# A change to a kernel

A Trainium2 kernel in Tile for eight cores. Each change is traced through the code before it is run; then its result is given, and at the end why.

## The inputs

From the reference program:

~~~python
D_MODEL = 1024
BATCH = 1
SEQ = 512
DEPTH = 1
CONV_DIM = 512
CONV_WIDTH = 31
GLA_HEADS = 4
GLA_DK = 128
GLA_DV = 256
GLA_LOWRANK = 16
GLA_TAU = 16.0
GLA_CHUNK = 64
QK_DIM = GLA_HEADS * GLA_DK
V_DIM = GLA_HEADS * GLA_DV
N_BRANCH = 2
N_GROUPS = 4
EXPERTS_PER_GROUP = 8
N_EXPERTS = N_GROUPS * EXPERTS_PER_GROUP
TOP_K = 2
D_EXPERT = 512
EPS = 1e-6
N_MOD = 6
IN_SIZES = (2 * CONV_DIM, QK_DIM, QK_DIM, V_DIM, V_DIM, GLA_LOWRANK, N_BRANCH * D_MODEL)
IN_DIM = 2 * CONV_DIM + 2 * QK_DIM + 2 * V_DIM + GLA_LOWRANK + N_BRANCH * D_MODEL
kernel_name = "hybrid_conv_gla_hmoe_adaln_block"
_drawn_inputs = setup_float32
def setup_float32(seed: int = 0) -> dict:
    key = jax.random.key(0)
    ks = jax.random.split(key, 32)
    f32 = jnp.float32
    L, D = DEPTH, D_MODEL
    def nrm(k, shape, scale):
        return jax.random.normal(k, shape, f32) * scale
    def gain(k, shape):
        return 1.0 + 0.05 * jax.random.normal(k, shape, f32)
    return {
        "x": jax.random.normal(ks[0], (BATCH, SEQ, D), f32),
        "c": jax.random.normal(ks[1], (BATCH, D), f32),
        "w_ada": nrm(ks[2], (L, D, N_MOD * D), 0.5 * D ** -0.5),
        "b_ada": nrm(ks[3], (L, N_MOD * D), 0.02),
        "g_norm1": gain(ks[4], (L, D)),
        "w_in": nrm(ks[5], (L, D, IN_DIM), D ** -0.5),
        "w_dw": nrm(ks[6], (L, CONV_WIDTH, 1, CONV_DIM), CONV_WIDTH ** -0.5),
        "b_dw": nrm(ks[7], (L, CONV_DIM), 0.02),
        "g_conv_ln": gain(ks[8], (L, CONV_DIM)),
        "b_conv_ln": nrm(ks[9], (L, CONV_DIM), 0.02),
        "w_conv_pw": nrm(ks[10], (L, CONV_DIM, D), CONV_DIM ** -0.5),
        "b_conv_pw": nrm(ks[11], (L, D), 0.02),
        "w_a2": nrm(ks[12], (L, GLA_LOWRANK, QK_DIM), GLA_LOWRANK ** -0.5),
        "b_a2": nrm(ks[13], (L, QK_DIM), 0.02),
        "g_gla_norm": gain(ks[14], (L, V_DIM)),
        "w_gla_o": nrm(ks[15], (L, V_DIM, D), V_DIM ** -0.5),
        "w_out": nrm(ks[16], (L, D, D), D ** -0.5),
        "g_norm2": gain(ks[17], (L, D)),
        "w_router_g": nrm(ks[18], (L, D, N_GROUPS), D ** -0.5),
        "b_router_g": nrm(ks[19], (L, N_GROUPS), 0.01),
        "w_router_e": nrm(ks[20], (L, D, N_EXPERTS), D ** -0.5),
        "b_router_e": nrm(ks[21], (L, N_EXPERTS), 0.01),
        "w1": nrm(ks[22], (L, N_EXPERTS, D, D_EXPERT), D ** -0.5),
        "w3": nrm(ks[23], (L, N_EXPERTS, D, D_EXPERT), D ** -0.5),
        "w2": nrm(ks[24], (L, N_EXPERTS, D_EXPERT, D), D_EXPERT ** -0.5),
        "w_ada_f": nrm(ks[25], (D, 2 * D), 0.5 * D ** -0.5),
        "b_ada_f": nrm(ks[26], (2 * D,), 0.02),
        "g_final": gain(ks[27], (D,)),
    }
def setup_float32(seed=0):
    import zlib
    import numpy as np
    out = dict(_drawn_inputs(seed))
    spreads = {}
    factors = {'b_ada': 3.148,
     'g_norm1': 4.174,
     'b_dw': 8.0,
     'g_conv_ln': 6.823,
     'b_conv_ln': 23.778,
     'b_conv_pw': 23.677,
     'b_a2': 8.0,
     'g_gla_norm': 7.477,
     'g_norm2': 3.353,
     'b_router_g': 8.0,
     'b_router_e': 31.064}
    for name, (base, spread) in spreads.items():
        noise = np.random.default_rng([zlib.crc32(name.encode()), seed]).standard_normal(out[name].shape)
        drawn = base * np.exp(spread * noise) if base else spread * noise
        out[name] = __import__('jax').numpy.asarray(drawn.astype(out[name].dtype))
    for name, factor in factors.items():
        out[name] = (out[name] * factor).astype(out[name].dtype)
    return out
def setup_inputs():
    return {k: jnp.asarray(v).astype(jnp.bfloat16) for k, v in setup_float32(0).items()}
~~~

## The kernel

This version passes the check below. Parts that the changes do not touch are left out, as marked.

~~~python
import numpy as np
import concourse.bass as bass
import concourse.tile as tile
from concourse import mybir
F32, F16, BF = mybir.dt.float32, mybir.dt.float16, mybir.dt.bfloat16
AF = mybir.ActivationFunctionType
OP = mybir.AluOpType
G8 = [list(range(8))]
ALL = ("core_a", "core_b", "hbm")
D, S, CAP = 1024, 512, 64
EPS = 1e-6
def input_shard_spec():
# ... lines 13 to 30 left out
def _pack(cols, dt):
    off, parts, o = {}, [], 0
    for k, v in cols.items():
        off[k] = (o, v.shape[1])
        o += v.shape[1]
        parts.append(v)
    return np.concatenate(parts, 1).astype(dt), off
def _consts():
    i = np.arange(128)
    r, c = i[:, None], i[None, :]
    sel = np.zeros((128, 4))
    sel[np.arange(32), np.arange(32) % 4] = 1
    selv = np.zeros((128, 12))
    for p in range(96):
        j, g = p % 12 // 3, p % 3
        selv[p, 4 * g + j] = 1
    sst = np.zeros((128, 2))
    sst[np.arange(16), np.arange(16) % 2] = 1
    a = {
        "ident": np.eye(128),
        "triu": (r <= c) * (-1 / 16.0),
        "rev": (r > c) * (-1 / 16.0),
# ... lines 53 to 59 stand in the diff
        "pos": np.tile((np.arange(64)[:, None] < np.arange(64)[None, :]) * 1.0, (2, 2)),
        "iota": np.tile(np.arange(1, CAP + 1)[None, :], (128, 1)),
# ... lines 62 to 70 stand in the diff
    def __init__(self, eng, tc):
        self._e, self._tc = eng, tc
    def __getattr__(self, n):
        f = getattr(self._e, n)
        def g(*a, **k):
            r = f(*a, **k)
            if hasattr(r, "ins"):
                self._tc.keep_in_program_order(r)
            return r
        return g
def kernel(tc: tile.TileContext, ins: dict, outs: list) -> None:
    nc = tc.nc
    V, A, T, P, SP = (Pin(e, tc) for e in (nc.vector, nc.scalar, nc.tensor, nc.gpsimd, nc.sync))
    out = outs[0]
    (cA_, oA), (cB_, oB) = _consts()
    cAd = nc.inline_tensor(cA_, name="cAd")
    cBd = nc.inline_tensor(cB_, name="cBd")
    pid = nc.sync.partition_id()
    head = pid // 2
    oth = head * 4 + 1 - pid
    with (
        tc.sbuf_pool(name="sb", bufs=1) as sb,
        tc.psum_pool(name="ps", bufs=1) as pp,
        nc.allow_non_contiguous_dma(reason="small vectors and column slices"),
        nc.allow_low_precision(reason="fp16 operands"),
    ):
# ... lines 97 to 103 stand in the diff
        def ld(out_, in_, window=4):
            r_ = SP.dma_start(out=out_, in_=in_)
            if window and len(loads) >= window:
                tc.add_manual_dep(r_.ins, loads[-window].ins.name, mybir.DependencyInfo(mybir.DependencyClass.Sync, mybir.DependencyReason.DATA), reason="paced")
            loads.append(r_)
            return r_
        modr = t([32, 512], F32, "modr")
        modr2 = t([96, 512], F32, "modr2")
        lnr = t([16, 512], F16, "lnr")
        oga = t([128, 8, 512], F16, "oga")
        ogr = oga[:]
        yr = [oga[:, 4 * i:4 * i + 4].rearrange("p a (b f) -> p (a b) f", b=2).bitcast(BF) for i in range(2)]
        zall = t([128, 8, 512], F16, "zall")
        u2r = zall[:]
        fr = [zall[:, 4 * i:4 * i + 4].rearrange("p a (b f) -> p (a b) f", b=2).bitcast(BF) for i in range(2)]
        mTr = t([128, 8, 64], F16, "mTr")
        cbr = t([128, 8, 4], F32, "cbr")
        shared = [modr, modr2, lnr, oga, zall, mTr, cbr]
        cA = t(list(cA_.shape), F16, "cA")
        cB = t(list(cB_.shape), F32, "cB")
        kA = {k: cA[:, o:o + n] for k, (o, n) in oA.items()}
        kB = {k: cB[:, o:o + n] for k, (o, n) in oB.items()}
        ident, ones = kA["ident"], kA["ones"]
        x_sb = t([128, 4, 1024], BF, "x_sb", tag="w1_2")
        csb = t([128, 1], BF, "csb")
        wa1 = t([128, 2048], BF, "wa1", tag="w3_3")
        b16 = t([20, 512], BF, "b16")
# ... lines 131 to 147 stand in the diff
        wqk = t([128, 8, 256], BF, "wqk", tag="w2_1")
        wv = t([128, 8, 256], BF, "wv", tag="w3_1")
# ... lines 150 to 170 stand in the diff
        def gather(dst, src, pat):
            s = next(sems)
            inc = cc.remote_dma_broadcast_einops(dst, src, remote_sem=s, repeat=pat)
            cc.wait_inc(s, inc, acquire=[dst])
        def a2a(dst, src, pat):
# ... lines 176 to 189 stand in the diff
        V.tensor_scalar(out=ch[:], in0=csb[:], scalar1=0.5, scalar2=None, op0=OP.mult)
        ca = t([128, 1], F32, "ca")
        V.scalar_tensor_tensor(out=ca[:], in0=th[:], scalar=1.0, in1=ch[:], op0=OP.add, op1=OP.mult)
        ca32 = t([128, 32], F16, "ca32")
        V.tensor_copy(out=ca32[:], in_=ca[:].to_broadcast([128, 32]))
        ARS = AF.Abs_reciprocal_sqrt
        def mod_partial(wt, dst):
            pm = ps([128, 512], name="pm")
# ... lines 198 to 231 stand in the diff
            T.matmul(pmod[:, i, :], lhsT=b16[0:4, 128 * i:128 * i + 128], rhs=ident[0:4, 0:4], start=False, stop=True)
        A1 = t([128, 8], F32, "A1")
        sh1 = t([128, 8], F32, "sh1")
        pv = pmod.rearrange("p i j -> p j i")
# ... lines 236 to 247 stand in the diff
        wgo = t([128, 8, 128], BF, "wgo")
        xo = t([128, 512], BF, "xo")
        wr = t([128, 8, 36], BF, "wr")
        brr = t([1, 36], BF, "brr")
        wa2x = t([128, 4096], BF, "wa2x", tag="w2_3")
        waf = t([128, 2048], BF, "waf", tag="w3_2")
        wo = [t([128, 4, 1024], BF, f"wo{i}", tag=["w2_2", "w3_3"][i]) for i in range(2)]
        w1t = [t([128, 8, 512], BF, f"w1_{e}") for e in range(2)]
        w3t = [t([128, 8, 512], BF, "w3_0"), None]
        w2t = [None] * 4
        def ld1(tile_, w, e):
            src = ins[w][0, e].rearrange("(k p) f -> p k f", p=128)
            n = src.shape[1] // 4
            for j in range(4):
                ld(tile_[:, n * j:n * j + n], src[:, n * j:n * j + n])
        for j in range(4):
            ld(wa2x[:, 1024 * j:1024 * j + 1024], ins["w_ada"][0, :, 2048 + 1024 * j:3072 + 1024 * j])
        for j in range(2):
            ld(waf[:, 1024 * j:1024 * j + 1024], ins["w_ada_f"][:, 1024 * j:1024 * j + 1024])
        ld(b16[12:16, :], ins["b_ada_f"].rearrange("(k f) -> k f", f=512))
        ld(b16[16:18, :], ins["g_norm2"].rearrange("o (k f) -> (o k) f", f=512))
        ld(b16[18:20, :], ins["g_final"].rearrange("(k f) -> k f", f=512))
        ld(wpw[:], ins["w_conv_pw"][0].rearrange("(r p) f -> p r f", p=64))
        ld(wgo[:], ins["w_gla_o"][0].rearrange("(r p) f -> p r f", p=128))
        for i in range(2):
            for j in range(2):
                ld(wo[i][:, 2 * j:2 * j + 2], ins["w_out"][0, 512 * i + 256 * j:512 * i + 256 * j + 256, :].rearrange("(k p) f -> p k f", p=128))
        for hf in range(2):
            ld(xo[64 * hf:64 * hf + 64, :], ins["x"][0, bass.ds(pid * 64, 64), 512 * hf:512 * hf + 512])
        ld(wr[:, :, 0:4], ins["w_router_g"][0].rearrange("(k p) f -> p k f", p=128))
        ld(wr[:, :, 4:36], ins["w_router_e"][0].rearrange("(k p) f -> p k f", p=128))
        ld(brr[:, 0:4], ins["b_router_g"][:, :])
        ld(brr[:, 4:36], ins["b_router_e"][:, :])
# ... lines 281 to 283 left out
        w3t[1] = t([128, 8, 512], BF, "w3_1b", tag="w3_1")
        ld1(w3t[1], "w3", 1)
        w2t[0] = t([128, 4, 1024], BF, "w2_0b", tag="w2_0")
        ld1(w2t[0], "w2", 0)
        w2t[1] = t([128, 4, 1024], BF, "w2_1b", tag="w2_1")
        ld1(w2t[1], "w2", 1)
        w1t.append(t([128, 8, 512], BF, "w1_2b", tag="w1_2"))
        ld1(w1t[2], "w1", 2)
        w3t.append(t([128, 8, 512], BF, "w3_2b", tag="w3_2"))
        ld1(w3t[2], "w3", 2)
        w1t.append(t([128, 8, 512], BF, "w1_3b", tag="w1_3"))
        ld1(w1t[3], "w1", 3)
        w3t.append(t([128, 8, 512], BF, "w3_3b", tag="w3_3"))
        ld1(w3t[3], "w3", 3)
        w2t[2] = t([128, 4, 1024], BF, "w2_2b", tag="w2_2")
# ... lines 299 to 309 stand in the diff
                T.matmul(pa[32 * j:32 * j + 32, :], lhsT=wa1p[:, 2 * j + kk, :], rhs=uT[:, 2 * j + kk], start=(kk == 0), stop=(kk == 1), tile_position=(0, 32 * j))
# ... lines 311 to 323 stand in the diff
            T.matmul(pb[:, i], lhsT=ls[:, i], rhs=kA["triu"], start=True, stop=True)
        prv = ps([128, 3, 128], name="prv")
        for i in range(3):
            T.matmul(prv[:, i], lhsT=kA["rev"], rhs=ls[:, i], start=True, stop=True)
        bc = tmp("bc")[:].rearrange("p (c i) -> p c i", c=4)
        e1 = tmp("e1")[:].rearrange("p (c i) -> p c i", c=4)
        e2 = tmp("e2")[:].rearrange("p (c i) -> p c i", c=4)
        qe = t([128, 4, 128], F32, "qe")
        ke = t([128, 4, 128], F32, "ke")
        pq3, pk3 = pq.rearrange("p (c i) -> p c i", c=4), pk.rearrange("p (c i) -> p c i", c=4)
        em = t([128, 2, 4], F32, "em")
        bsm = t([128, 4, 1], F32, "bsm")
        V.tensor_copy(out=bsm[:], in_=pb[:, :, 63:64])
# ... lines 337 to 385 stand in the diff
        A.activation(out=Ts[0], in_=pu[:, 0], func=AF.Copy, scale=emm[:, 1:2])
        u0 = tmp("u0")[:, 0:256]
        V.tensor_copy(out=u0, in_=pu[:, 0])
        V.scalar_tensor_tensor(out=Ss[:, 0], in0=u0, scalar=eml[:, 1:2], in1=pu[:, 1], op0=OP.mult, op1=OP.add)
# ... lines 390 to 400 stand in the diff
            for i in range(4):
# ... lines 402 to 444 stand in the diff
        A.copy(out=mu[:], in_=plm[:])
# ... lines 446 to 452 stand in the diff
        zn = tmp("zn", 64, F16)
        V.tensor_tensor(out=zn[:], in0=zc[:], in1=mu[:], op=OP.subtract)
        V.tensor_tensor(out=zn[:], in0=zn[:], in1=rl[:], op=OP.mult)
# ... lines 456 to 517 stand in the diff
        def rms_rows(src, name):
            sq = t([128, 1], F32, "sq" + name)
            A.activation(out=junk2[:, 0:512], in_=src, func=AF.Square, accum_out=sq[:])
# ... lines 521 to 527 stand in the diff
        rs2 = rms_rows(h[:], "2")
        table(AF.Exp)
        V.tensor_tensor(out=hs[:], in0=h[:], in1=vecs["sc2"][:], op=OP.mult)
        V.scalar_tensor_tensor(out=u2[:], in0=hs[:], scalar=rs2[:], in1=vecs["sh2"][:], op0=OP.mult, op1=OP.add)
        gather(u2r, u2[:], "R p f -> S p R f")
        put = ps([128, 4, 128], F16, name="put")
        for j in range(4):
            T.transpose(put[:, j], u2[:, 128 * j:128 * j + 128], ident)
        u2T = t([128, 4, 128], F16, "u2T")
        V.tensor_copy(out=u2T[:], in_=put[:])
        pl_ = ps([128, 36], name="plg")
        for k in range(8):
            for half in range(2):
                T.matmul(pl_[64 * half:64 * half + 64, :], lhsT=u2T[:, k % 4, 64 * (k // 4):64 * (k // 4) + 64], rhs=wr[:, k, :], start=(k == 0), stop=False, tile_position=(0, 64 * half))
        for half in range(2):
            T.matmul(pl_[64 * half:64 * half + 64, :], lhsT=ones[0:1, 0:64], rhs=brr[:], start=False, stop=True, tile_position=(0, 64 * half))
        lg = t([128, 36], F32, "lg")
        V.tensor_copy(out=lg[:], in_=pl_[:])
        gm = t([128, 8], F32, "gm")
        V.tensor_reduce(out=gm[:, 0:1], in_=lg[:, 0:4], axis=mybir.AxisListType.X, op=OP.max)
        V.tensor_scalar(out=gm[:, 1:2], in0=gm[:, 0:1], scalar1=-1.0, scalar2=None, op0=OP.mult)
        eg = t([128, 4], F32, "eg")
        A.activation(out=eg[:], in_=lg[:, 0:4], func=AF.Exp, bias=gm[:, 1:2], accum_out=gm[:, 2:3])
        bigm = t([128, 4], F32, "bigm")
        V.tensor_scalar(out=bigm[:], in0=lg[:, 0:4], scalar1=gm[:, 0:1], scalar2=-1e30, op0=OP.is_lt, op1=OP.mult)
        lem = t([128, 4, 8], F32, "lem")
        V.tensor_tensor(out=lem[:], in0=lg[:, 4:36].rearrange("p (g e) -> p g e", g=4), in1=bigm[:].unsqueeze(2).to_broadcast([128, 4, 8]), op=OP.add)
        lemf = lem[:].rearrange("p g e -> p (g e)")
        mx = t([128, 8], F32, "mx")
        V.max(out=mx[:], in_=lemf)
        nv = t([128, 1], F32, "nv")
        V.tensor_scalar(out=nv[:], in0=mx[:, 0:1], scalar1=-1.0, scalar2=None, op0=OP.mult)
        ee = t([128, 32], F32, "ee")
        A.activation(out=ee[:], in_=lemf, func=AF.Exp, bias=nv[:])
        e2_ = t([128, 1], F32, "e2_")
        A.activation(out=e2_[:], in_=mx[:, 1:2], func=AF.Exp, bias=nv[:])
        den = t([128, 2], F32, "den")
        V.scalar_tensor_tensor(out=den[:, 0:1], in0=e2_[:], scalar=1.0, in1=gm[:, 2:3], op0=OP.add, op1=OP.mult)
        V.reciprocal(out=den[:, 1:2], in_=den[:, 0:1])
        V.tensor_scalar(out=ee[:], in0=ee[:], scalar1=den[:, 1:2], scalar2=None, op0=OP.mult)
# ... lines 568 to 573 stand in the diff
        ppos = ps([128, 32], name="ppos")
        T.matmul(ppos[:], lhsT=kA["pos"][0:64, :], rhs=mk[0:64, :], start=True, stop=False)
        for r in range(1, 8):
            T.matmul(ppos[:, 4 * r:32], lhsT=ones[0:64, :], rhs=mk[0:64, 0:32 - 4 * r], start=False, stop=(r == 7))
        posm = t([128, 32], F16, "posm")
        V.scalar_tensor_tensor(out=posm[:], in0=ppos[:], scalar=1.0, in1=mk[:], op0=OP.add, op1=OP.mult)
        Pm = t([128, CAP, 32], F16, "Pm", tag="uT")
        V.tensor_tensor(out=Pm[:], in0=iotaM[:], in1=posm[:].unsqueeze(1).to_broadcast([128, CAP, 32]), op=OP.is_equal)
        c16r = t([128, 32], F16, "c16r")
        V.tensor_copy(out=c16r[:], in_=cbf)
        Pr = Pm[:].rearrange("p s (r e) -> p r e s", r=8)
        xg = t([128, 8, 256], F16, "xg", tag="wcr")
        for q in range(4):
            px = [ps([128, 256], name=f"px{hf}") for hf in range(2)]
            for r in range(8):
                for hf in range(2):
                    T.matmul(px[hf][:], lhsT=u2r[64 * hf:64 * hf + 64, r, 128 * q:128 * q + 128], rhs=Pr[64 * hf:64 * hf + 64, r], start=(r == 0), stop=(r == 7), tile_position=(64 * hf, 0))
            V.tensor_copy(out=xg[:, q], in_=px[0][:])
            A.copy(out=xg[:, 4 + q], in_=px[1][:])
        hid = t([128, 4, 4, 64], F16, "hid", tag="v")
        ye = t([128, 2, 1024], BF, "ye")
        wsl = t([128, 2], F32, "wsl")
        PT = t([128, 2, 8, 64], F16, "PT", tag="dg")
        def up(e):
            ph = ps([128, 2, 4, 64], name="ph")
# ... lines 599 to 607 left out
        def down(q):
            for hf in range(2):
                pe_ = ps([128, 512], name="pye")
                for f in range(4):
                    for j in range(2):
                        e = 2 * q + j
                        T.matmul(pe_[64 * j:64 * j + 64, :], lhsT=hid[:, e, f], rhs=w2t[e][:, f, 512 * hf:512 * hf + 512], start=(f == 0), stop=(f == 3), tile_position=(0, 64 * j))
                A.activation(out=ye[:, q, 512 * hf:512 * hf + 512], in_=pe_[:], func=AF.Copy, scale=wsl[:, q:q + 1])
        up(0)
        ppt = ps([128, 2, 8, 64], F16, name="ppt")
        for q in range(2):
            for r in range(8):
                for j in range(2):
                    T.transpose(ppt[64 * j:64 * j + 64, q, r], Pr[0:64, r, 2 * q + j], ident[0:64, 0:64], tile_position=(0, 64 * j))
        A.copy(out=PT[:], in_=ppt[:])
        pws = ps([128, 2], name="pws")
        for q in range(2):
            for r in range(8):
                for j in range(2):
                    e = 2 * q + j
                    T.matmul(pws[64 * j:64 * j + 64, q:q + 1], lhsT=Pr[0:64, r, e], rhs=c16r[0:64, 4 * r + e:4 * r + e + 1], start=(r == 0), stop=(r == 7), tile_position=(0, 64 * j))
        V.tensor_copy(out=wsl[:], in_=pws[:])
        up(1)
        up(2)
# ... lines 632 to 638 stand in the diff
            yp = ypt[:, c2]
            for s2 in range(4):
                py_ = ps([128, 2, 256], name="pys")
                for s in range(2):
                    for q in range(2):
                        for hf in range(2):
                            c0 = 512 * hf + 256 * c2
                            T.matmul(py_[64 * hf:64 * hf + 64, s], lhsT=PT[:, q, 2 * s2 + s], rhs=ye[:, q, c0:c0 + 256], start=(q == 0), stop=(q == 1), tile_position=(0, 64 * hf))
                if s2 % 2 == 0:
                    V.tensor_copy(out=yp[:, 2 * s2:2 * s2 + 2], in_=py_[:])
# ... lines 649 to 654 stand in the diff
            pyt = ps([128, 256], name="pyt")
            for r in range(8):
                T.matmul(pyt[:], lhsT=idb[:], rhs=yr[c2][:, r], start=(r == 0), stop=(r == 7))
            V.tensor_tensor(out=h2[:, cs], in0=pyt[:], in1=vecs["ga2"][:, cs], op=OP.mult)
            V.tensor_tensor(out=h2[:, cs], in0=h2[:, cs], in1=h[:, cs], op=OP.add)
            A.activation(out=junk2[:, cs], in_=h2[:, cs], func=AF.Square, accum_out=sqf[:, c2:c2 + 1])
        prf = ps([128, 1], name="prf")
# ... lines 662 to 668 stand in the diff
            fin = t([128, 256], BF, "fin", bufs=2)
            V.scalar_tensor_tensor(out=fin[:], in0=h2[:, cs], scalar=rsf[:], in1=vecs["shf"][:, cs], op0=OP.mult, op1=OP.add)
            gather(fr[c2], fin[:], "R p f -> S p R f")
            for hf in range(2):
                eng = (SP, A)[hf]
                eng.dma_start(out=out[0].rearrange("(r p) f -> p r f", p=64)[:, :, 512 * hf + 256 * c2:512 * hf + 256 * c2 + 256], in_=fr[c2][64 * hf:64 * hf + 64])
        cc_cm.__exit__(None, None, None)
~~~

## The check

Each version is built for the chip and then run in the instruction-level simulator with its race detector on. The run must end, and the outputs must be finite and agree with the reference within bounds. A version can fail by a data race, a semaphore race, a deadlock, NaN or inf, wrong values, a read of memory that it has not written, or a refusal by the build. The simulator fills memory that was never written with NaN and refuses most reads of bytes that still belong to an earlier tile. Tile gives a tile its slot at its first write; tiles of one tag take their slots in the order in which the code first writes them, while other ready work may be reordered; a deadlock over slots is found when the kernel is built.

## Change 1, to the kernel above

~~~diff
--- before.py
+++ after.py
@@ -53,7 +53,6 @@
         "mask": (r <= c) * 1.0,
         "ones": np.ones((128, 128)),
         "mean": np.full((128, 32), 1.0 / 512),
-        "sel": sel,
         "selv": selv,
         "sst": sst,
         "dident": (r % 64 == np.arange(64)[None, :]) * 1.0,
@@ -62,9 +61,8 @@
     }
     b = {
         "pair": (r % 64 == c % 64) * 1.0,
+        "e16": (r == 16) * 1.0,
         "sel": sel,
-        "e16": (r == 16) * 1.0,
-        "eps": np.full((128, 1), EPS),
     }
     return _pack(a, np.float16), _pack(b, np.float32)
 class Pin:
@@ -97,7 +95,7 @@
         def t(shape, dt, name, tag=None, bufs=1):
             return sb.tile(shape, dt, name=name, tag=tag or name, bufs=bufs)
         def tmp(name, p=128, dt=F32):
-            return sb.tile([p, 512], dt, name=name, tag="tmp", bufs=5)
+            return sb.tile([p, 512], dt, name=name, tag="tmp", bufs=8)
         def ps(shape, dt=F32, name="p"):
             return pp.tile(shape, dt, name=name, tag="ps", bufs=8)
         loads = []
@@ -131,17 +129,17 @@
         vt = t([32, 128], BF, "vt")
         wa1p = t([128, 8, 32], BF, "wa1p")
         wa2f = t([128, 128], BF, "wa2f")
+        eps = t([128, 1], F32, "eps")
+        dm = t([1, 1], F32, "dm")
+        def table(func):
+            A.activation(out=dm[:], in_=eps[0:1], func=func)
+        V.memset(eps[:], EPS)
         V.memset(vt[:], 0.0)
         V.memset(wa1p[:], 0.0)
         V.memset(wa2f[:], 0.0)
         zp = t([128, 544], F16, "zp")
         V.memset(zp[:, 0:32], 0.0)
-        A.dma_start(out=csb[:], in_=ins["c"].rearrange("o (p f) -> (o p) f", p=128))
-        A.dma_start(out=wa1[:], in_=ins["w_ada"][0, :, 0:2048])
-        A.dma_start(out=cA[:], in_=cAd[:])
-        A.dma_start(out=cB[:], in_=cBd[:])
-        for i in range(4):
-            ld(x_sb[:, i], ins["x"][0, 128 * i:128 * i + 128, :], 0)
+        table(AF.Tanh)
         w_in = ins["w_in"]
         def win(c0, n):
             return w_in[0, :, bass.ds(c0, n)].rearrange("(k p) f -> p k f", p=128)
@@ -150,21 +148,31 @@
         wcr = t([128, 2, 8, 128], BF, "wcr")
         wcg, wr_ = wcr[:, 0], wcr[:, 1]
         wgt = t([128, 8, 256], BF, "wgt", tag="w1_3")
-        ld(wa1p[:, :, 0:16], win(4096, 16), 0)
-        ld(wqk[:, :, 0:128], win(head * 128 + 1024, 128), 0)
+        ld(cA[:], cAd[:], 0)
+        ld(csb[:], ins["c"].rearrange("o (p f) -> (o p) f", p=128), 0)
+        for i in range(2):
+            ld(x_sb[:, i], ins["x"][0, 128 * i:128 * i + 128, :], 0)
+        ld(wa1[:], ins["w_ada"][0, :, 0:2048], 0)
+        for i in range(2, 4):
+            ld(x_sb[:, i], ins["x"][0, 128 * i:128 * i + 128, :], 0)
         ld(vt[0:8, :], ins["g_norm1"].rearrange("o (k p) -> (o k) p", p=128), 0)
         ld(b16[0:12, :], ins["b_ada"].rearrange("o (k f) -> (o k) f", f=512), 0)
-        for j in range(4):
-            P.dma_start(out=wa2f[32 * j:32 * j + 16, :], in_=ins["w_a2"][0])
-        P.dma_start(out=wa2f[16:17, :], in_=ins["b_a2"][:, :])
+        ld(wqk[:, :, 0:128], win(head * 128 + 1024, 128), 0)
+        ld(wa1p[:, :, 0:16], win(4096, 16), 0)
+        ld(cB[:], cBd[:], 0)
+        ld(wcg[:, :, 0:64], win(pid * 64, 64))
+        ld(wcg[:, :, 64:128], win(pid * 64 + 512, 64))
+        ld(wqk[:, :, 128:256], win(head * 128 + 1536, 128))
+        ld(wr_, win(pid * 128 + 3072, 128))
+        ld(wv[:, :, 0:128], win(pid * 128 + 2048, 128))
+        ld(wv[:, :, 128:256], win(oth * 128 + 2048, 128))
         P.dma_start(out=vt[8:9, :], in_=ins["g_gla_norm"][:, :])
         P.dma_start(out=vt[9:10, :], in_=ins["b_conv_pw"][:, :])
-        ld(wqk[:, :, 128:256], win(head * 128 + 1536, 128))
-        ld(wcg[:, :, 0:64], win(pid * 64, 64))
-        ld(wcg[:, :, 64:128], win(pid * 64 + 512, 64))
-        ld(wv[:, :, 0:128], win(pid * 128 + 2048, 128))
-        ld(wv[:, :, 128:256], win(oth * 128 + 2048, 128))
-        ld(wr_, win(pid * 128 + 3072, 128))
+        P.dma_start(out=vt[10:11, 0:64], in_=ins["b_dw"][:, :])
+        P.dma_start(out=vt[11:12, 0:64], in_=ins["g_conv_ln"][:, :])
+        P.dma_start(out=vt[12:13, 0:64], in_=ins["b_conv_ln"][:, :])
+        P.dma_start(out=vt[16:32, 0:64], in_=ins["w_dw"][0, 0:31:2, 0, :])
+        P.dma_start(out=vt[17:32, 64:128], in_=ins["w_dw"][0, 1:31:2, 0, :])
         cc_cm = tc.collective(replica_groups=G8, shared_outs=[x_[:] for x_ in shared], sems=14)
         cc = cc_cm.__enter__()
         sems = iter(cc.sems)
@@ -176,14 +184,11 @@
             s = next(sems)
             inc = cc.remote_dma_broadcast_einops(dst, src, remote_sem=s, rearrange=pat)
             cc.wait_inc(s, inc, acquire=[dst])
-        P.dma_start(out=vt[10:11, 0:64], in_=ins["b_dw"][:, :])
-        P.dma_start(out=vt[11:12, 0:64], in_=ins["g_conv_ln"][:, :])
-        P.dma_start(out=vt[12:13, 0:64], in_=ins["b_conv_ln"][:, :])
-        P.dma_start(out=vt[16:32, 0:64], in_=ins["w_dw"][0, 0:31:2, 0, :])
-        P.dma_start(out=vt[17:32, 64:128], in_=ins["w_dw"][0, 1:31:2, 0, :])
-        dm = t([1, 8], F32, "dm")
-        def table(func):
-            A.activation(out=dm[0:1, 0:1], in_=kB["eps"][0:1, :], func=func)
+        wz = ps([128, 512], name="wz")
+        def warm(n):
+            for _ in range(n):
+                T.matmul(wz[:], lhsT=ident, rhs=cA[:, 0:512], start=True, stop=True)
+        warm(6)
         th = t([128, 1], F32, "cth")
         A.activation(out=th[:], in_=csb[:], func=AF.Tanh, scale=0.5)
         ch = t([128, 1], F32, "chalf")
@@ -198,34 +203,37 @@
             for j in range(4):
                 T.matmul(pm[32 * j:32 * j + 32, :], lhsT=ca32[:], rhs=wt[:, 512 * j:512 * j + 512], start=True, stop=True, tile_position=(0, 32 * j))
             A.copy(out=dst, in_=pm[:])
-        xn = t([128, 4, 1024], F16, "xn", tag="w1_0")
+        xn = t([128, 4, 1024], F16, "xn", tag="w2_0")
         ssx = t([128, 4], F32, "ssx")
         rsx = t([128, 4], F32, "rsx")
         junk = t([128, 1024], F16, "junk")
         junk2 = t([128, 1024], F16, "junk2")
         sq_a = lambda i: A.activation(out=junk[:], in_=x_sb[:, i], func=AF.Square, accum_out=ssx[:, i:i + 1])
         sq_v = lambda i: V.scalar_tensor_tensor(out=junk2[:], in0=x_sb[:, i], scalar=1.0, in1=x_sb[:, i], op0=OP.mult, op1=OP.mult, accum_out=ssx[:, i:i + 1])
-        nrm = lambda a, b: A.activation(out=rsx[:, a:b], in_=ssx[:, a:b], func=ARS, scale=1.0 / D, bias=kB["eps"])
+        nrm = lambda a, b: A.activation(out=rsx[:, a:b], in_=ssx[:, a:b], func=ARS, scale=1.0 / D, bias=eps[:])
         sq_a(0)
         sq_v(1)
         msrc = tmp("msrc")
         mod_partial(wa1, msrc[:])
         gather(modr[:], msrc[0:128:32, :], "R p f -> S (R p) f")
-        nrm(0, 2)
+        for j in range(4):
+            P.dma_start(out=wa2f[32 * j:32 * j + 16, :], in_=ins["w_a2"][0])
+        P.dma_start(out=wa2f[16:17, :], in_=ins["b_a2"][:, :])
         sq_a(2)
         sq_v(3)
-        nrm(2, 4)
+        table(ARS)
+        nrm(0, 4)
         for i in range(4):
             V.tensor_scalar(out=xn[:, i], in0=x_sb[:, i], scalar1=rsx[:, i:i + 1], scalar2=None, op0=OP.mult)
+        xT = [ps([128, 2, 512], F16, name=f"pt{kk}") for kk in range(4)]
+        for i in range(4):
+            for k in range(8):
+                T.transpose(xT[k // 2][:, k % 2, 128 * i:128 * i + 128], xn[:, i, 128 * k:128 * k + 128], ident)
         pvt = ps([128, 32], name="pvt")
         T.matmul(pvt[:], lhsT=vt[:], rhs=ident[0:32, 0:32], start=True, stop=True)
         vT = t([128, 32], F32, "vT")
         V.tensor_copy(out=vT[:], in_=pvt[:])
         g1s, ggl, bpw, bdw, lng, lnb = vT[:, 0:8], vT[:, 8:9], vT[:, 9:10], vT[0:64, 10:11], vT[0:64, 11:12], vT[0:64, 12:13]
-        xT = [ps([128, 2, 512], F16, name=f"pt{kk}") for kk in range(4)]
-        for i in range(4):
-            for k in range(8):
-                T.transpose(xT[k // 2][:, k % 2, 128 * i:128 * i + 128], xn[:, i, 128 * k:128 * k + 128], ident)
         pmod = ps([128, 4, 4], name="pmod")
         for i in range(4):
             T.matmul(pmod[:, i, :], lhsT=modr[:, 128 * i:128 * i + 128], rhs=kB["sel"][0:32, :], start=True, stop=False)
@@ -236,12 +244,14 @@
         V.scalar_tensor_tensor(out=A1[:].rearrange("p (j i) -> p j i", j=2), in0=pv[:, 2:4, :], scalar=1.0, in1=g1s.rearrange("p (j i) -> p j i", j=2), op0=OP.add, op1=OP.mult)
         V.tensor_copy(out=sh1[:].rearrange("p (j i) -> p j i", j=2), in_=pv[:, 0:2, :])
         uT = t([128, 8, 512], F16, "uT")
-        for k in range(8):
+        for k in (0, 4, 1, 2, 5, 3, 6, 7):
             src = xT[k // 2][:, k % 2, :]
-            if k in (1, 4, 6):
+            if k in (4, 5, 6):
                 A.activation(out=uT[:, k], in_=src, func=AF.Identity, scale=A1[:, k:k + 1], bias=sh1[:, k:k + 1])
             else:
                 V.tensor_scalar(out=uT[:, k], in0=src, scalar1=A1[:, k:k + 1], scalar2=sh1[:, k:k + 1], op0=OP.mult, op1=OP.add)
+        msr = t([128, 3, 512], F32, "msr", tag="w2_0")
+        V.memset(msr[0:1, 0, 0:1], 0.0)
         ld(wgt[:, :, 0:128], win(pid * 128 + 4112, 128))
         ld(wgt[:, :, 128:256], win(pid * 128 + 5136, 128))
         wpw = t([64, 8, 128], BF, "wpw")
@@ -299,11 +309,13 @@
         ld1(w2t[2], "w2", 2)
         w2t[3] = t([128, 4, 1024], BF, "w2_3b", tag="w2_3")
         ld1(w2t[3], "w2", 3)
-        def projT(w, c0, name):
+        def projT(w, c0, name, order=range(8)):
             p_ = ps([128, 512], name=name)
-            for k in range(8):
-                T.matmul(p_[:], lhsT=w[:, k, c0:c0 + 128], rhs=uT[:, k], start=(k == 0), stop=(k == 7))
+            order = list(order)
+            for n_, k in enumerate(order):
+                T.matmul(p_[:], lhsT=w[:, k, c0:c0 + 128], rhs=uT[:, k], start=(n_ == 0), stop=(n_ == 7))
             return p_
+        pq = projT(wqk, 0, "pq", (0, 4, 1, 2, 5, 3, 6, 7))
         pa = ps([128, 512], name="pa1")
         for kk in range(2):
             for j in range(4):
@@ -311,13 +323,19 @@
         a1 = t([128, 512], F16, "a1")
         A.activation(out=a1[:], in_=pa[:], func=AF.Identity, bias=kB["e16"])
         table(AF.Softplus)
-        pq = projT(wqk, 0, "pq")
+        pc = projT(wcg, 0, "pc")
         pg = ps([128, 4, 128], name="pg")
         for i in range(4):
             T.matmul(pg[:, i], lhsT=a1[:, 128 * i:128 * i + 128], rhs=wa2f[:], start=True, stop=True)
         ls = t([128, 4, 128], F16, "ls")
         A.activation(out=ls[:], in_=pg[:], func=AF.Softplus, scale=-1.0)
         table(AF.Exp)
+        sg = tmp("sg", 64)
+        A.activation(out=sg[:], in_=pc[64:128, :], func=AF.Tanh, scale=0.5)
+        V.scalar_tensor_tensor(out=zp[0:64, 30:542], in0=sg[:], scalar=1.0, in1=pc[0:64, :], op0=OP.add, op1=OP.mult)
+        dg = t([128, 16, 64], F16, "dg")
+        P.tensor_tensor(out=dg[:], in0=kA["dident"].unsqueeze(1).to_broadcast([128, 16, 64]), in1=vT[:, 16:32].unsqueeze(2).to_broadcast([128, 16, 64]), op=OP.mult)
+        P.tensor_copy(out=zp[64:128, 31:543], in_=zp[0:64, 30:542])
         pk = projT(wqk, 128, "pk")
         pb = ps([128, 4, 128], name="pb")
         for i in range(4):
@@ -337,49 +355,68 @@
         for c2 in (slice(0, 2), slice(2, 4)):
             V.tensor_tensor(out=bc[:, c2], in0=pb[:, c2], in1=bsm[:, c2].to_broadcast([128, 2, 128]), op=OP.subtract)
             V.tensor_scalar(out=bc[:, c2], in0=bc[:, c2], scalar1=40.0, scalar2=-40.0, op0=OP.min, op1=OP.max)
-        A.activation(out=em[:, 0].unsqueeze(2), in_=bsm[:], func=AF.Exp)
-        A.activation(out=em[:, 1].unsqueeze(2), in_=pb[:, :, 127:128], func=AF.Exp)
         el = tmp("el")[:, 0:384].rearrange("p (c i) -> p c i", c=3)
         A.activation(out=el, in_=prv[:], func=AF.Exp)
         for c2 in (slice(0, 2), slice(2, 4)):
             A.activation(out=e1[:, c2], in_=bc[:, c2], func=AF.Exp)
             A.activation(out=e2[:, c2], in_=bc[:, c2], func=AF.Exp, scale=-1.0)
+        A.activation(out=em[:, 0].unsqueeze(2), in_=bsm[:], func=AF.Exp)
+        A.activation(out=em[:, 1].unsqueeze(2), in_=pb[:, :, 127:128], func=AF.Exp)
         pkt = ps([128, 3, 128], name="pkt")
         for i in range(3):
             for k in range(8):
                 T.matmul(pkt[:, i], lhsT=uT[:, k, 128 * i:128 * i + 128], rhs=wqk[:, k, 128:256], start=(k == 0), stop=(k == 7))
         klt = t([128, 3, 128], F16, "klt")
-        V.tensor_tensor(out=klt[:], in0=pkt[:], in1=el, op=OP.mult)
         for c2 in (slice(0, 2), slice(2, 4)):
             V.scalar_tensor_tensor(out=qe[:, c2], in0=pq3[:, c2], scalar=128 ** -0.5, in1=e1[:, c2], op0=OP.mult, op1=OP.mult)
             V.tensor_tensor(out=ke[:, c2], in0=pk3[:, c2], in1=e2[:, c2], op=OP.mult)
-        pc = projT(wcg, 0, "pc")
-        sg = tmp("sg", 64)
-        A.activation(out=sg[:], in_=pc[64:128, :], func=AF.Tanh, scale=0.5)
+        V.tensor_tensor(out=klt[:], in0=pkt[:], in1=el, op=OP.mult)
+        pz = ps([64, 512], name="pz")
+        for m in range(16):
+            T.matmul(pz[:], lhsT=dg[:, m, :], rhs=zp[:, 2 * m:2 * m + 512], start=(m == 0), stop=(m == 15))
+        zc = t([64, 512], F16, "zc")
+        A.activation(out=zc[:], in_=pz[:], func=AF.Identity, scale=0.5, bias=bdw)
+        zq = t([64, 512], BF, "zq")
+        A.activation(out=zq[:], in_=zc[:], func=AF.Square)
+        pat = ps([128, 4, 128], name="pat")
+        for i in range(4):
+            T.matmul(pat[:, i], lhsT=ke[:, i], rhs=qe[:, i], start=True, stop=True)
+        aT = t([128, 4, 128], F16, "aT")
+        pr = projT(wr_, 0, "pr")
+        pl = ps([64, 512], name="pl")
+        T.matmul(pl[0:32, :], lhsT=kA["mean"][0:64, :], rhs=zc[:], start=True, stop=True, tile_position=(0, 0))
+        T.matmul(pl[32:64, :], lhsT=kA["mean"][0:64, :], rhs=zq[:], start=True, stop=True, tile_position=(0, 32))
+        V.tensor_tensor(out=aT[:], in0=pat[:], in1=kA["mask"].unsqueeze(1).to_broadcast([128, 4, 128]), op=OP.mult)
+        ths = tmp("ths")
+        A.activation(out=ths[:], in_=pr[:], func=AF.Tanh, scale=0.5)
+        table(ARS)
+        lns = t([64, 512], F16, "lns")
+        V.tensor_copy(out=lns[:], in_=pl[:])
+        gather(lnr[:], lns[0:64:32, :], "R p f -> S (R p) f")
+        idb = t([128, 128], BF, "idb")
+        P.tensor_copy(out=idb[:], in_=ident)
+        iotaM = t([128, CAP, 32], F16, "iotaM")
+        P.tensor_copy(out=iotaM[:], in_=kA["iota"].unsqueeze(2).to_broadcast([128, CAP, 32]))
+        sr = tmp("sr")
+        V.scalar_tensor_tensor(out=sr[:], in0=ths[:], scalar=1.0, in1=pr[:], op0=OP.add, op1=OP.mult)
         v = t([128, 4, 256], F16, "v")
         for i2 in range(2):
             pvv = ps([128, 2, 256], name="pvv")
             for i in range(2):
                 for k in range(8):
                     T.matmul(pvv[:, i], lhsT=uT[:, k, 256 * i2 + 128 * i:256 * i2 + 128 * i + 128], rhs=wv[:, k, :], start=(k == 0), stop=(k == 7))
-            A.copy(out=v[:, 2 * i2:2 * i2 + 2], in_=pvv[:])
-        V.scalar_tensor_tensor(out=zp[0:64, 30:542], in0=sg[:], scalar=1.0, in1=pc[0:64, :], op0=OP.add, op1=OP.mult)
-        P.tensor_copy(out=zp[64:128, 31:543], in_=zp[0:64, 30:542])
-        dg = t([128, 16, 64], F16, "dg")
-        P.tensor_tensor(out=dg[:], in0=kA["dident"].unsqueeze(1).to_broadcast([128, 16, 64]), in1=vT[:, 16:32].unsqueeze(2).to_broadcast([128, 16, 64]), op=OP.mult)
-        idb = t([128, 128], BF, "idb")
-        P.tensor_copy(out=idb[:], in_=ident)
-        iotaM = t([128, CAP, 32], F16, "iotaM")
-        P.tensor_copy(out=iotaM[:], in_=kA["iota"].unsqueeze(2).to_broadcast([128, CAP, 32]))
-        pat = ps([128, 4, 128], name="pat")
-        for i in range(4):
-            T.matmul(pat[:, i], lhsT=ke[:, i], rhs=qe[:, i], start=True, stop=True)
-        aT = t([128, 4, 128], F16, "aT")
-        V.tensor_tensor(out=aT[:], in0=pat[:], in1=kA["mask"].unsqueeze(1).to_broadcast([128, 4, 128]), op=OP.mult)
+            if i2 == 0:
+                A.copy(out=v[:, 0:2], in_=pvv[:])
+            else:
+                V.tensor_copy(out=v[:, 2:4], in_=pvv[:])
         pu = ps([128, 2, 256], name="pu")
         pu2 = ps([128, 256], name="pu2")
         for i in range(3):
             T.matmul(pu[:, i] if i < 2 else pu2[:], lhsT=klt[:, i], rhs=v[:, i], start=True, stop=True)
+        plm = ps([64, 512], name="plm")
+        plv = ps([64, 512], name="plv")
+        T.matmul(plm[:], lhsT=kA["sst"][0:16, 0:1].to_broadcast([16, 64]), rhs=lnr[:], start=True, stop=True)
+        T.matmul(plv[:], lhsT=kA["sst"][0:16, 1:2].to_broadcast([16, 64]), rhs=lnr[:], start=True, stop=True)
         Ss = tmp("Ss")[:].rearrange("p (c i) -> p c i", c=2)
         Ts = [tmp(f"Ts{i}")[:, 0:256] for i in range(3)]
         emm, eml = em[:, 0, :], em[:, 1, :]
@@ -390,11 +427,6 @@
         A.activation(out=Ts[1], in_=Ss[:, 0], func=AF.Copy, scale=emm[:, 2:3])
         V.scalar_tensor_tensor(out=Ss[:, 1], in0=Ss[:, 0], scalar=eml[:, 2:3], in1=pu2[:], op0=OP.mult, op1=OP.add)
         A.activation(out=Ts[2], in_=Ss[:, 1], func=AF.Copy, scale=emm[:, 3:4])
-        pr = projT(wr_, 0, "pr")
-        ths = tmp("ths")
-        A.activation(out=ths[:], in_=pr[:], func=AF.Tanh, scale=0.5)
-        sr = tmp("sr")
-        V.scalar_tensor_tensor(out=sr[:], in0=ths[:], scalar=1.0, in1=pr[:], op0=OP.add, op1=OP.mult)
         po = [ps([128, 4, 128], name=f"po{h_}") for h_ in range(2)]
         for h_ in range(2):
             hs_ = slice(128 * h_, 128 * h_ + 128)
@@ -402,43 +434,6 @@
                 T.matmul(po[h_][:, i], lhsT=v[:, i, hs_], rhs=aT[:, i], start=True, stop=(i == 0))
                 if i > 0:
                     T.matmul(po[h_][:, i], lhsT=Ts[i - 1][:, hs_], rhs=qe[:, i], start=False, stop=True)
-        gh = t([128, 1], F32, "gh")
-        V.tensor_scalar(out=gh[:], in0=ggl, scalar1=0.5, scalar2=None, op0=OP.mult)
-        ogf = tmp("ogf")
-        V.tensor_tensor(out=ogf[:], in0=po[0].rearrange("p c i -> p (c i)"), in1=sr[:], op=OP.mult)
-        o2 = t([128, 2, 512], BF, "o2", tag="junk")
-        for h_ in range(2):
-            A.activation(out=o2[:, h_], in_=po[h_].rearrange("p c i -> p (c i)"), func=AF.Square)
-        table(ARS)
-        pss = ps([128, 512], name="pss")
-        pz = ps([64, 512], name="pz")
-        for m in range(16):
-            T.matmul(pz[:], lhsT=dg[:, m, :], rhs=zp[:, 2 * m:2 * m + 512], start=(m == 0), stop=(m == 15))
-        for h_ in range(2):
-            T.matmul(pss[:], lhsT=ones, rhs=o2[:, h_], start=(h_ == 0), stop=(h_ == 1))
-        rsb = tmp("rsb")
-        A.activation(out=rsb[:], in_=pss[:], func=ARS, scale=1.0 / 256, bias=kB["eps"])
-        og = t([128, 512], F16, "og")
-        V.scalar_tensor_tensor(out=og[:], in0=ogf[:], scalar=gh[:], in1=rsb[:], op0=OP.mult, op1=OP.mult)
-        gather(ogr, og[:], "R p f -> S p R f")
-        zc = t([64, 512], F16, "zc")
-        A.activation(out=zc[:], in_=pz[:], func=AF.Identity, scale=0.5, bias=bdw)
-        zq = t([64, 512], BF, "zq")
-        A.activation(out=zq[:], in_=zc[:], func=AF.Square)
-        pl = ps([64, 512], name="pl")
-        T.matmul(pl[0:32, :], lhsT=kA["mean"][0:64, :], rhs=zc[:], start=True, stop=True, tile_position=(0, 0))
-        T.matmul(pl[32:64, :], lhsT=kA["mean"][0:64, :], rhs=zq[:], start=True, stop=True, tile_position=(0, 32))
-        lns = t([64, 512], F16, "lns")
-        V.tensor_copy(out=lns[:], in_=pl[:])
-        gather(lnr[:], lns[0:64:32, :], "R p f -> S (R p) f")
-        gts = []
-        for b in range(2):
-            pgt = projT(wgt, 128 * b, "pgt")
-            gts.append(pgt)
-        plm = ps([64, 512], name="plm")
-        plv = ps([64, 512], name="plv")
-        T.matmul(plm[:], lhsT=kA["sst"][0:16, 0:1].to_broadcast([16, 64]), rhs=lnr[:], start=True, stop=True)
-        T.matmul(plv[:], lhsT=kA["sst"][0:16, 1:2].to_broadcast([16, 64]), rhs=lnr[:], start=True, stop=True)
         mu = tmp("mu", 64, F16)
         mq = tmp("mq", 64)
         rl = tmp("rl", 64, F16)
@@ -446,7 +441,7 @@
         A.activation(out=mq[:], in_=plm[:], func=AF.Square)
         V.tensor_tensor(out=mq[:], in0=plv[:], in1=mq[:], op=OP.subtract)
         V.tensor_scalar(out=mq[:], in0=mq[:], scalar1=0.0, scalar2=None, op0=OP.max)
-        A.activation(out=rl[:], in_=mq[:], func=ARS, bias=kB["eps"][0:64])
+        A.activation(out=rl[:], in_=mq[:], func=ARS, bias=eps[0:64])
         table(AF.Tanh)
         lgh = t([64, 2], F32, "lgh")
         V.tensor_scalar(out=lgh[:], in0=vT[0:64, 11:13], scalar1=0.5, scalar2=None, op0=OP.mult)
@@ -456,62 +451,82 @@
         V.tensor_scalar(out=zn[:], in0=zn[:], scalar1=lgh[:, 0:1], scalar2=lgh[:, 1:2], op0=OP.mult, op1=OP.add)
         tz = tmp("tz", 64, F16)
         A.activation(out=tz[:], in_=zn[:], func=AF.Tanh)
+        table(ARS)
         zz = t([64, 512], F16, "zz")
         V.scalar_tensor_tensor(out=zz[:], in0=tz[:], scalar=1.0, in1=zn[:], op0=OP.add, op1=OP.mult)
         gather(zall[0:64], zz[:], "R p f -> S p R f")
+        gh = t([128, 1], F32, "gh")
+        V.tensor_scalar(out=gh[:], in0=ggl, scalar1=0.5, scalar2=None, op0=OP.mult)
+        ogf = tmp("ogf")
+        V.tensor_tensor(out=ogf[:], in0=po[0].rearrange("p c i -> p (c i)"), in1=sr[:], op=OP.mult)
+        o2 = t([128, 2, 512], BF, "o2", tag="junk")
+        for h_ in range(2):
+            A.activation(out=o2[:, h_], in_=po[h_].rearrange("p c i -> p (c i)"), func=AF.Square)
+        pss = ps([128, 512], name="pss")
+        for h_ in range(2):
+            T.matmul(pss[:], lhsT=ones, rhs=o2[:, h_], start=(h_ == 0), stop=(h_ == 1))
+        rsb = tmp("rsb")
+        A.activation(out=rsb[:], in_=pss[:], func=ARS, scale=1.0 / 256, bias=eps[:])
+        table(AF.Tanh)
+        og = t([128, 512], F16, "og")
+        V.scalar_tensor_tensor(out=og[:], in0=ogf[:], scalar=gh[:], in1=rsb[:], op0=OP.mult, op1=OP.mult)
+        gather(ogr, og[:], "R p f -> S p R f")
+        for g in range(3):
+            mod_partial(wa2x[:, 2048 * g:2048 * g + 2048] if g < 2 else waf, msr[:, g])
+        gather(modr2[:], msr[0:128:32], "R p g f -> S (R p g) f")
         gt = []
         for b in range(2):
+            pgt = projT(wgt, 128 * b, "pgt")
             tg = tmp(f"tg{b}")
-            A.activation(out=tg[:], in_=gts[b][:], func=AF.Tanh, scale=0.5)
+            A.activation(out=tg[:], in_=pgt[:], func=AF.Tanh, scale=0.5)
             g_ = t([128, 512], F16, f"gt{b}")
             V.tensor_scalar(out=g_[:], in0=tg[:], scalar1=0.5, scalar2=0.5, op0=OP.mult, op1=OP.add)
             gt.append(g_)
-        msr = t([128, 3, 512], F32, "msr", tag="msr")
-        for g in range(3):
-            mod_partial(wa2x[:, 2048 * g:2048 * g + 2048] if g < 2 else waf, msr[:, g])
-        gather(modr2[:], msr[0:128:32], "R p g f -> S (R p g) f")
-        pyg = ps([128, 512], name="pyg")
-        for r in range(8):
-            T.matmul(pyg[:], lhsT=wgo[:, r, :], rhs=ogr[:, r], start=(r == 0), stop=(r == 7))
-        mm2 = tmp("mm2")
-        V.tensor_tensor(out=mm2[:], in0=pyg[:], in1=gt[1][:], op=OP.mult)
         pyc = ps([128, 512], name="pyc")
         for r in range(8):
             T.matmul(pyc[:], lhsT=wpw[:, r, :], rhs=zall[0:64, r], start=(r == 0), stop=(r == 7))
         mm1 = tmp("mm1")
         V.scalar_tensor_tensor(out=mm1[:], in0=pyc[:], scalar=bpw, in1=gt[0][:], op0=OP.add, op1=OP.mult)
+        mm2 = tmp("mm2")
         mT = t([128, 512], F16, "mT", tag="zq")
-        V.tensor_tensor(out=mT[:], in0=mm1[:], in1=mm2[:], op=OP.add)
+        for c2 in (slice(0, 256), slice(256, 512)):
+            pyg = ps([128, 256], name="pyg")
+            for r in range(8):
+                T.matmul(pyg[:], lhsT=wgo[:, r, :], rhs=ogr[:, r, c2], start=(r == 0), stop=(r == 7))
+            V.tensor_tensor(out=mm2[:, c2], in0=pyg[:], in1=gt[1][:, c2], op=OP.mult)
+            V.tensor_tensor(out=mT[:, c2], in0=mm1[:, c2], in1=mm2[:, c2], op=OP.add)
         a2a(mTr[:], mT[:].rearrange("p (s f) -> p s f", s=8), "R p S f -> S p R f")
-        vecs = {}
         mhi = t([96, 512], F16, "mhi", tag="a1")
         mlo = t([96, 512], F16, "mlo", tag="ls")
         V.tensor_copy(out=mhi[:], in_=modr2[:])
         V.tensor_tensor(out=mlo[:], in0=modr2[:], in1=mhi[:], op=OP.subtract)
-        for vi, n in enumerate(["ga1", "sh2", "sc2", "ga2", "shf", "scf"]):
+        vecs = {}
+        vnames = ["ga1", "sh2", "sc2", "ga2", "shf", "scf"]
+        def mod_vec(n, gain=False):
+            vi = vnames.index(n)
             pm = ps([128, 512], name="pvec")
-            for hf in range(2):
-                q = 2 * vi + hf
-                T.matmul(pm[64 * hf:64 * hf + 64, :], lhsT=kA["selv"][0:96, q:q + 1].to_broadcast([96, 64]), rhs=mhi[:], start=True, stop=False, tile_position=(0, 64 * hf))
-            for hf in range(2):
-                q = 2 * vi + hf
-                T.matmul(pm[64 * hf:64 * hf + 64, :], lhsT=kA["selv"][0:96, q:q + 1].to_broadcast([96, 64]), rhs=mlo[:], start=False, stop=False, tile_position=(0, 64 * hf))
-            for hf in range(2):
-                q = 2 * vi + hf
-                T.matmul(pm[64 * hf:64 * hf + 64, :], lhsT=ident[0:20, 4 + q:5 + q].to_broadcast([20, 64]), rhs=b16[:], start=False, stop=True, tile_position=(0, 64 * hf))
+            def rows(dst, lhs, rhs, start, stop):
+                for hf in range(2):
+                    T.matmul(dst[64 * hf:64 * hf + 64, :], lhsT=lhs(hf), rhs=rhs, start=start, stop=stop, tile_position=(0, 64 * hf))
+            sv = lambda hf: kA["selv"][0:96, 2 * vi + hf:2 * vi + hf + 1].to_broadcast([96, 64])
+            rows(pm, sv, mhi[:], True, False)
+            rows(pm, sv, mlo[:], False, False)
+            rows(pm, lambda hf: ident[0:20, 4 + 2 * vi + hf:5 + 2 * vi + hf].to_broadcast([20, 64]), b16[:], False, True)
             vecs[n] = t([128, 512], F32, "v_" + n)
             A.copy(out=vecs[n][:], in_=pm[:])
-        for gi, n in enumerate(["sc2", "scf"]):
-            pm = ps([128, 512], name="pgn")
-            for hf in range(2):
-                q = 16 + 2 * gi + hf
-                T.matmul(pm[64 * hf:64 * hf + 64, :], lhsT=ident[0:20, q:q + 1].to_broadcast([20, 64]), rhs=b16[:], start=True, stop=True, tile_position=(0, 64 * hf))
-            V.scalar_tensor_tensor(out=vecs[n][:], in0=vecs[n][:], scalar=1.0, in1=pm[:], op0=OP.add, op1=OP.mult)
-        table(ARS)
+            if gain:
+                q = 16 if n == "sc2" else 18
+                pg_ = ps([128, 512], name="pgn")
+                rows(pg_, lambda hf: ident[0:20, q + hf:q + hf + 1].to_broadcast([20, 64]), b16[:], True, True)
+                V.scalar_tensor_tensor(out=vecs[n][:], in0=vecs[n][:], scalar=1.0, in1=pg_[:], op0=OP.add, op1=OP.mult)
+        mod_vec("ga1")
         py = ps([128, 512], name="py")
         for k in range(8):
             for hf in range(2):
                 T.matmul(py[64 * hf:64 * hf + 64, :], lhsT=mTr[:, k], rhs=wo[k // 4][:, k % 4, 512 * hf:512 * hf + 512], start=(k == 0), stop=(k == 7), tile_position=(0, 64 * hf))
+        mod_vec("sc2", True)
+        mod_vec("sh2")
+        table(ARS)
         h = t([128, 512], F32, "h")
         V.tensor_tensor(out=h[:], in0=py[:], in1=vecs["ga1"][:], op=OP.mult)
         V.tensor_tensor(out=h[:], in0=h[:], in1=xo[:], op=OP.add)
@@ -521,7 +536,7 @@
             pr_ = ps([128, 1], name="prr")
             T.matmul(pr_[:], lhsT=kB["pair"], rhs=sq[:], start=True, stop=True)
             rs = t([128, 1], F32, "rs" + name)
-            A.activation(out=rs[:], in_=pr_[:], func=ARS, scale=1.0 / D, bias=kB["eps"])
+            A.activation(out=rs[:], in_=pr_[:], func=ARS, scale=1.0 / D, bias=eps[:])
             return rs
         hs = t([128, 512], F32, "hs", tag="qe")
         u2 = t([128, 512], F16, "u2")
@@ -568,6 +583,10 @@
         comb = t([128, 32], F32, "comb")
         V.scalar_tensor_tensor(out=comb[:], in0=lemf, scalar=mx[:, 1:2], in1=ee[:], op0=OP.is_ge, op1=OP.mult)
         a2a(cbr[:], comb[:].rearrange("p (s e) -> p s e", s=8), "R p S e -> S p R e")
+        for n in ("ga2", "shf"):
+            mod_vec(n)
+        mod_vec("scf", True)
+        warm(4)
         cbf = cbr[:].rearrange("p r e -> p (r e)")
         mk = t([128, 32], F16, "mk")
         V.tensor_scalar(out=mk[:], in0=cbf, scalar1=0.0, scalar2=None, op0=OP.is_gt)
@@ -632,7 +651,6 @@
         down(0)
         up(3)
         down(1)
-        table(ARS)
         h2 = t([128, 512], F32, "h2", tag="ke")
         ypt = t([128, 2, 8, 256], BF, "ypt", tag="w1_0")
         for c2 in range(2):
@@ -649,6 +667,7 @@
                 else:
                     A.copy(out=yp[:, 2 * s2:2 * s2 + 2], in_=py_[:])
             a2a(yr[c2], yp, "R p S f -> S p R f")
+        table(ARS)
         sqf = t([128, 2], F32, "sqf")
         for c2 in range(2):
             cs = slice(256 * c2, 256 * c2 + 256)
@@ -662,7 +681,7 @@
         for c2 in range(2):
             T.matmul(prf[:], lhsT=kB["pair"], rhs=sqf[:, c2:c2 + 1], start=(c2 == 0), stop=(c2 == 1))
         rsf = t([128, 1], F32, "rsf")
-        A.activation(out=rsf[:], in_=prf[:], func=ARS, scale=1.0 / D, bias=kB["eps"])
+        A.activation(out=rsf[:], in_=prf[:], func=ARS, scale=1.0 / D, bias=eps[:])
         V.tensor_tensor(out=h2[:], in0=h2[:], in1=vecs["scf"][:], op=OP.mult)
         for c2 in range(2):
             cs = slice(256 * c2, 256 * c2 + 256)
~~~

### Trace

1. Hunks in order.
 - Constants: `sel` leaves `a`; `eps` leaves `b`; `e16` moves ahead of `sel`.
 - `tmp` goes from bufs 5 to 8.
 - New `eps` tile, `dm` shrinks to [1, 1], `table` is defined earlier.
 - Loads are reordered; several move from `A` to `SP`. The `vt` rows that `P` loads are issued before the collective opens.
 - New PSUM tile `wz` and `warm(6)`.
 - `xn` goes to tag `w2_0`; `nrm(0, 4)` replaces two calls; transposes precede `pvt`.
 - `uT` and `pq` get an order; `msr` goes to tag `w2_0` with an early memset.
 - The conv branch, `pr`, the `lnr` gather, `plm`/`plv` and the `zall` gather move earlier; `ogr` follows `zall`.
 - `pyg` splits in halves; `mod_vec` replaces two loops; `warm(4)` is added; two `table(ARS)` calls move.

2. Constants. `pmod` reads `kB["sel"][0:32, :]`, still in `b`. The printed users of `kA` name `ident`, `selv`, `sst`, `mean`, `mask`, `ones`, `rev`, `triu`, `dident`, `pos` and `iota`. Offsets come from `_pack`, so the move of `e16` carries through. Every printed `kB["eps"]` is replaced by `eps[:]` or `eps[0:64]`, written by `V.memset(eps[:], EPS)` before `table(AF.Tanh)` reads `eps[0:1]`. The in and out shapes there are both [1, 1].

3. Space. `tmp` grows by 3 × 2048 = 6144 bytes per partition. The separate `msr` tag, 3 × 512 × 4 = 6144 bytes, disappears into `w2_0`, which must hold 8192 for `xn` and `w2_0b` anyway. `eps` adds one 32-byte pad unit. `cA` loses 8 bytes. Net growth is about nothing.

4. Is tag `w2_0` safe with three tiles? The first writes in code order are `xn` (V.tensor_scalar), `V.memset(msr[0:1, 0, 0:1], 0.0)`, then `ld1(w2t[0], "w2", 0)`. The memset takes the slot once the transposes have read `xn`. It sits after the `uT` work on V, which already needs those transposes. The load then waits on SP until `gather(modr2[:], msr[0:128:32], ...)` has read `msr`.
 Could SP block something the gather needs? Ahead of `w2_0b` on SP are `wa2x`, `waf`, `b16`, `wpw`, `wgo`, `wo`, `xo`, `wr`, `brr` and `w3_1b`; behind it only `w2`, `w1` and `w3` expert tiles. `w3_1b` waits for `wv`, last read by `pvv`, which precedes the gather. Nothing before the gather reads an expert tile. Lines 281 to 283 are left out and lie ahead of `w3_1b`. No cycle appears.
 Each `msr[:, g]` is fully written by `A.copy(out=dst, in_=pm[:])`, so the gather reads written rows.

5. PSUM: does `wz` starve the eight slots? It is written at `warm(6)` and again at `warm(4)`, so it holds one slot until then and leaves seven drawn from the free pool.
 First stretch: `pm`, four `xT`, `pvt` and `pmod` make 7, plus `wz` is 8. `pq` comes next; `pm`, `pvt` and `pmod` have been copied out by work that does not need `pq`.
 Middle: `pq, pa, pc, pg, pk, pb, prv, pkt`. `pg` needs `a1`, which ends `pa`; `pb` needs `ls`, which ends `pg`. At `pkt` the live tiles are `pq, pc, pk, pb, prv, pkt`, six at most. `pz` needs `zp`, so `pc` has ended. `pat` makes seven, and its operands `ke` and `qe` end `pk` and `pq`.
 Later: `pr` follows `pat`; `pl` needs `zc`, ending `pz`. Then `pu, pu2, plm, plv, po0, po1` are six, the first four drained by A and V without help from later T work. `mod_vec("ga1")`, `py`, `mod_vec("sc2", True)` and `mod_vec("sh2")` hold five at most. Seven suffices.

6. Warm matmuls: `cA[:, 0:512]` needs 512 columns. `ident`, `triu`, `rev`, `mask` and `ones` alone are 5 × 128 = 640. The operands are F16, the output is one bank of 512 F32, and the result is never read. The constants are finite.

7. `tmp` liveness with eight slots, in first-write order as far as `rsb`: `msrc, sg, bc, el, e1, e2, ths, sr, Ts0, u0, Ss, Ts1, Ts2, mu, mq, rl, zn, tz, ogf, rsb`. `sr` lives until `ogf`. At `rl`: `sr`, three `Ts`, `Ss` and `mu, mq, rl` are eight even if none of the `Ts` has gone; `u0` ended at `Ss[:, 0]`. `Ss` ends at `Ts[2]`, so `zn` fits. `tz` comes after `rl` has consumed `mq`. The `po` matmuls that release the `Ts` precede none of this on T in a harmful way: they need only `v`, `aT`, `qe` and `Ts`.

8. Engine order, each queue pinned. A: `ls, sg, el, e1/e2, em, zc, zq, ths, v, Ts0`. T: `pc, pg, pk, pb, prv, pkt, pz, pat, pr, pl, pvv, pu`. V: `zp, bsm, bc, qe, ke, klt, aT, lns, sr, v`. P: `dg`, then the `zp` copy, then the `lnr` gather. `sg` needs `pc`; `zp` needs `sg`; `e1` needs `bc`; `pat` needs `qe`; `zc` needs `pz`, which needs `dg` and P's copy; `ths` needs `pr`, behind `pat` on T. `sr` needs `ths`, and `lns` needs `pl`, behind `zq`. Every edge points backwards in code order, so no loop forms.

9. Conv bytes. `zp[:, 0:32]` is zeroed; then columns 30 to 541 land below and 31 to 542 above. Trip m=0 reads 0..511, m=8 reads 16..527, m=15 reads 30..541. All are written. `vT[:, 16:32]` comes from `vt` rows loaded on P before `pvt`.

10. Collectives: twelve exchanges (`modr, lnr, zall, ogr, modr2, mTr, u2r, cbr`, two `yr`, two `fr`) against 14 semaphores. Can a peer's `u2r` write hit `zall` while `pyc` reads it? A peer's `u2` needs `mTr`, hence this core's `mT`, which needs `mm1` and so the finished `pyc`. Both `pyg` halves also precede the `mT` send, which protects `oga` from `yr`. The source `msr` is tracked just as `msrc` is, a tag-shared source.

11. Values. `pq` uses `start=(n_ == 0)` and `stop=(n_ == 7)`, so the odd k order still sums all eight. `uT` visits (0, 4, 1, 2, 5, 3, 6, 7), each once. `mod_vec` maps `vi` 0 to 5 to `selv` columns 0..11 and `b16` rows 4..15; gains are rows 16/17 and 18/19. The flags run True/False, False/False, False/True, with the halves in different quadrants. The Trainium skill's PSUM page makes clearing per bank and quadrant, so neither half disturbs the other. `po` closes each group i before opening i+1.
 `mhi` and `mlo` now live past the router in tags `a1` and `ls`; no printed later tile takes those tags. `scf`, `ga2` and `shf` are built before `h2` uses them.

12. `table` moves change only which set is loaded; the Trainium skill's ScalarE page says a load is placed before every activation that needs one. `nrm(0, 4)` follows all four square sums.

13. Weighing. No fault was followed to a failure. The riskiest access is `msr` in `w2_0` between `xn` and `w2_0b`; it closes with `V.memset(msr[0:1, 0, 0:1], 0.0)` ahead of the load. Next is `wz` holding a bank, which closes by the count in step 5 if slots come from a free pool. The forecast is a pass, with residual doubt on slot deadlock.

Verdict before the run: it passes the check (chance of passing: 82 in 100).

### Result

The version passed the check.

## Why change 1 passed

A near version deadlocked:

~~~text
concourse.bass_interp.DeadlockException: Deadlock detected!
Tile msr_265 (needed by I-641, InstTensorCopy from kernel.py::74) is waiting for a slot of tag 'w2_0' of pool 'sb' (bufs=1); all of that tag's slots are held by w2_0b_318.
Tile pyg_706 (needed by I-707, InstMatmult from kernel.py::74) is waiting for a slot of tag 'ps' of pool 'ps' (bufs=8); all of that tag's slots are held by pgt_656, pgt_669, pm_636, pm_642, pm_648, pyc_682, pyg_695, wz_159.
Tile w3_3b_343 (needed by I-344, InstDMACopy from kernel.py::74) is waiting for a slot of tag 'w3_3' of pool 'sb' (bufs=1); all of that tag's slots are held by wo1_276.
[cut]
~~~

From that version to this one:

~~~diff
--- before.py
+++ after.py
@@ -252,4 +252,5 @@
                 V.tensor_scalar(out=uT[:, k], in0=src, scalar1=A1[:, k:k + 1], scalar2=sh1[:, k:k + 1], op0=OP.mult, op1=OP.add)
         msr = t([128, 3, 512], F32, "msr", tag="w2_0")
+        V.memset(msr[0:1, 0, 0:1], 0.0)
         ld(wgt[:, :, 0:128], win(pid * 128 + 4112, 128))
         ld(wgt[:, :, 128:256], win(pid * 128 + 5136, 128))
~~~

Three tiles share the single slot of tag "w2_0": `xn`, `msr` and `w2_0b`. Tile hands out the slot at the first write, so code order of first writes decides who holds it.

In the near version the first write of `msr` is the `A.copy(out=dst, in_=pm[:])` of `mod_partial`, called for `msr` only after `ld1(w2t[0], "w2", 0)`. The message shows the result: `msr_265`, needed by an InstTensorCopy, waits for 'w2_0', held by `w2_0b_318`. That tile is freed only after `down(0)`, which needs `modr2`'s vectors through `h` and `u2`, hence `msr`: a cycle. The 'ps' line is likely a consequence: three `pm` tiles cannot be copied into `msr`, and with two `pgt`, `pyc`, `pyg` and `wz` they fill eight slots. The 'w3_3' line likely follows too, since `wo1` is read only at `py`.

The added line `V.memset(msr[0:1, 0, 0:1], 0.0)` makes `msr`'s first write precede that load. The slot then goes `xn`, `msr`, `w2_0b`; the load waits until the `modr2` gather has read `msr`. The memset itself waits only for the transposes of `xn`, which the preceding `uT` work already needs. `msr` is later written in full before being read, so the zero has no effect on values.

On a chip. No chip run of this version is shown, and a pass in the simulator leaves that open.

The trace in hindsight. The forecast was right. Step 4 decided it: it put the memset before the load and followed SP's queue to the gather. It rested partly on left-out lines, as it said.

Step 5 is incomplete: its count leaves out the stretch of `pss`, three `pm`, two `pgt`, `pyc` and `pyg`; the near run shows seven such tiles plus `wz` held there. They drain once `msr` has its slot, so "Seven suffices" held.

Step 5 also says "`pm`, four `xT`, `pvt` and `pmod` make 7, plus `wz` is 8", which is right.

Step 4 is false at "behind it only `w2`, `w1` and `w3` expert tiles": SP also issues half of the output stores at the end, and the list of what stands ahead leaves out `wgt`. `wgt` is the first tile of tag `w1_3` and the stores come after the `modr2` gather, so the conclusion stands.

The pass settles the doubt over slot deadlock.

To carry over. When a tile moves into a one-slot tag that a later prefetch also uses, check that its first write, not its `t()` call, stands before the prefetch's first write, and that its last reader does not depend on what that prefetch holds up.
